# A change to a kernel

A Trainium2 kernel in Tile. Each change is traced through the code before it is run; then its result is given, and at the end why.

## The inputs

From the reference program:

~~~python
D_MODEL = 1024
BATCH = 1
SEQ = 1024
DEPTH = 1
HEAD_DIM = 64
D_MIX = D_MODEL
A_GROUPS = 4
A_WIDTH = A_GROUPS * HEAD_DIM
B_HEADS = 12
B_WIDTH = B_HEADS * HEAD_DIM
CHUNK = 128
DILATED_CONFIGS = ((128, 1), (512, 4), (2048, 16))
NUM_BUCKETS = 32
MAX_DISTANCE = 2048
D_FF = 2816
CONV_WIDTH = 3
IN_COLS = 2 * A_WIDTH + 3 * B_WIDTH
NORM_EPS = 1e-6
NEG_INF = -1e30
kernel_name = "hybrid_gmlp_dilated_attn_convffn"
_first_inputs = setup_inputs
_narrow_inputs = setup_inputs
_drawn_inputs = setup_inputs
def setup_inputs(seed: int = 0) -> dict:
    key = jax.random.key(seed)
    ks = jax.random.split(key, 20)
    f32 = jnp.float32
    def nrm(k, shape, s):
        return jax.random.normal(k, shape, f32) * s
    L = DEPTH
    return {
        "x": jax.random.normal(ks[0], (BATCH, SEQ, D_MODEL), f32),
        "norm_mix_pre": 1.0 + nrm(ks[1], (L, D_MODEL), 0.01),
        "norm_mix_post": 1.0 + nrm(ks[2], (L, D_MODEL), 0.01),
        "norm_ffn_pre": 1.0 + nrm(ks[3], (L, D_MODEL), 0.01),
        "norm_ffn_post": 1.0 + nrm(ks[4], (L, D_MODEL), 0.01),
        "w_in": nrm(ks[5], (L, D_MODEL, IN_COLS), D_MODEL ** -0.5),
        "ln_v_gain": 1.0 + nrm(ks[6], (L, A_GROUPS, HEAD_DIM), 0.01),
        "ln_v_bias": nrm(ks[7], (L, A_GROUPS, HEAD_DIM), 0.01),
        "spatial_w": nrm(ks[8], (L, A_GROUPS, CHUNK, CHUNK), CHUNK ** -0.5),
        "spatial_b": 1.0 + nrm(ks[9], (L, A_GROUPS, CHUNK), 0.01),
        "rel_bias": nrm(ks[10], (NUM_BUCKETS, B_HEADS), 0.5),
        "w_out": nrm(ks[11], (L, D_MIX, D_MODEL), D_MIX ** -0.5),
        "w_gate": nrm(ks[12], (L, D_MODEL, D_FF), D_MODEL ** -0.5),
        "w_up": nrm(ks[13], (L, D_MODEL, D_FF), D_MODEL ** -0.5),
        "conv_w": nrm(ks[14], (L, CONV_WIDTH, D_FF), CONV_WIDTH ** -0.5),
        "conv_b": nrm(ks[15], (L, D_FF), 0.01),
        "w_down": nrm(ks[16], (L, D_FF, D_MODEL), D_FF ** -0.5),
    }
def setup_inputs(seed=0):
    import zlib
    import numpy as np
    out = dict(_first_inputs(seed))
    spreads = {}
    factors = {'norm_mix_pre': 4.969,
     'norm_mix_post': 6.789,
     'norm_ffn_pre': 7.203,
     'norm_ffn_post': 8.0,
     'ln_v_gain': 8.0,
     'ln_v_bias': 8.0,
     'spatial_b': 8.0,
     'conv_b': 8.0}
    for name, (base, spread) in spreads.items():
        noise = np.random.default_rng([zlib.crc32(name.encode()), seed]).standard_normal(out[name].shape)
        drawn = base * np.exp(spread * noise) if base else spread * noise
        out[name] = __import__('jax').numpy.asarray(drawn.astype(out[name].dtype))
    for name, factor in factors.items():
        out[name] = (out[name] * factor).astype(out[name].dtype)
    return out
def setup_inputs(seed=0):
    out = dict(_narrow_inputs(seed))
    wider = {'norm_mix_post': 5.05,
     'norm_ffn_pre': 6.21,
     'norm_ffn_post': 8.51,
     'ln_v_gain': 9.23,
     'ln_v_bias': 9.01,
     'spatial_b': 7.09,
     'conv_b': 7.24}
    for name, times in wider.items():
        mean = out[name].mean()
        out[name] = (mean + times * (out[name] - mean)).astype(out[name].dtype)
    return out
def setup_inputs(seed=0):
    import zlib
    import numpy as np
    out = dict(_drawn_inputs(seed))
    spreads = {}
    factors = {}
    for name, (base, spread) in spreads.items():
        noise = np.random.default_rng([zlib.crc32(name.encode()), seed]).standard_normal(out[name].shape)
        drawn = base * np.exp(spread * noise) if base else spread * noise
        out[name] = __import__('jax').numpy.asarray(drawn.astype(out[name].dtype))
    for name, factor in factors.items():
        out[name] = (out[name] * factor).astype(out[name].dtype)
    return out
~~~

## The kernel

This version passes the check below. Parts that the changes do not touch are left out, as marked.

~~~python
import math
from collections import deque
import numpy as np
import concourse.bass as bass
import concourse.tile as tile
from concourse import mybir
from concourse.masks import make_identity
F = mybir.dt.float32
R = mybir.dt.float32r
AF = mybir.ActivationFunctionType
OP = mybir.AluOpType
AX = mybir.AxisListType
ET = mybir.EngineType
T = 1024
D = 1024
NT = T // 128
KT = D // 128
HEADS = 12
DFF = 2816
NF = DFF // 128
NP = NF // 2
EPS = 1e-6
FILL = ((0, 11), (4, 6, 3), (3, 7, 2, 4), (0, 3, 2, 1, 2))
FILL_AT = {0: ((9, 4), (4, 2, 5), (6, 2, 5, 0), (0, 1, 4, 1, 5)),
# ... lines 25 to 27 left out
FILL_FIRST = 4
WQK_HI = 'aa'
WO_HI = 'dadaddda'
WO_LO = 'pppppppd'
WO_AT = {0: (0, 1), 1: (), 2: (2, 3), 3: (4, 5), 4: (6, 7)}
L = 1152
NCOP = 128
NEG = -1e30
def build(tc, x, g1, g2, g3, g4, w_in, ln_g, ln_b, sp_w, sp_b, rel, w_out, w_gate, w_up,
          conv_w, conv_b, w_down, onehot, lnm, out):
    nc = tc.nc
    pe, act, dve, pool, sp = nc.tensor, nc.scalar, nc.vector, nc.gpsimd, nc.sync
    PSUM = bass.MemoryType.PSUM
    ENG = {"a": act, "d": dve, "p": pool}
    def split(hi, lo, src, hi_eng, lo_eng):
        if hi_eng is act:
            act.activation(hi, src, AF.Copy)
        elif hi_eng is pool:
            pool.tensor_scalar(hi, src, 1.0, None, op0=OP.mult)
        else:
            dve.tensor_copy(hi, src)
        lo_eng.tensor_sub(lo, src, hi.bitcast(F))
    def bcast(ap, n):
        return bass.AP(tensor=ap.tensor, offset=ap.offset, ap=[[0, 128], [1, n]])
    cms = {}
    def open_pool(key, **kw):
        cms[key] = tc.tile_pool(name=key, **kw)
        return cms[key].__enter__()
    def close_pool(key):
        cms.pop(key).__exit__(None, None, None)
    with tc.manual_schedule(engines={ET.PE, ET.SP}), \
            tc.tile_pool(name="const", bufs=1) as cp, \
            tc.tile_pool(name="st", bufs=24) as stp, \
            tc.tile_pool(name="dr", bufs=1, space=bass.MemoryType.DRAM) as dr, \
            tc.tile_pool(name="ps", bufs=1, space=PSUM) as ps:
        mp = open_pool("mp", bufs=32, reuse_waits="tile")
        rp = open_pool("rp", bufs=2, reuse_waits="tile")
        def bank(tag, n, nm):
            return ps.tile([128, 512], F, tag=tag, name=nm, bufs=n)
        def bS(nm):
            return bank("S", 3, nm)
        def bP(nm):
            return bank("P", 2, nm)
        def bO(nm):
            return bank("O", 1, nm)
        def bD(nm):
            return bank("D", 2, nm)
        def htile(nm, dt=R):
            return mp.tile([128, 1024], dt, tag="M", name=nm)
        def mtile(nm, dt=F):
            return mp.tile([128, 1024], dt, tag="M", name=nm)
        def raw(nm):
            return rp.tile([128, 1024], F, tag="raw", name=nm)
        def stat(nm, n=1):
            return stp.tile([128, 4], F, tag="st", name=nm)[:, :n]
        ident = cp.tile([128, 128], F, name="ident")
        make_identity(nc, ident)
        half = cp.tile([128, 1], F, name="half")
        pool.memset(half, -0.5)
        rows = raw("rows")
        cols = cp.tile([128, 100], F, name="cols")
        cw0, cb0, cbs, cg3 = 0, 66, 88, 92
        x1d = dr.tile([T, D], F, name="x1d")
        gd = dr.tile([HEADS, L], F, name="gd")
        gcop = dr.tile([HEADS, NCOP, L], F, name="gcop")
        sD = dr.tile([7, 128, NP, 512], F, name="sD")
        def rstd_of(ss, nm, n=1, width=float(D)):
            m = stat(nm + "m", n)
            pool.tensor_scalar(m, ss, 1.0 / width, EPS, op0=OP.mult, op1=OP.add)
            r = stat(nm + "r", n)
            pool.tensor_tensor(r, m, half.to_broadcast([128, n]), op=OP.pow)
            return r
        HM = {}
        def rstd_half(ss, hf, nm):
            m = stat(nm + "m%d" % hf)
            pool.tensor_scalar(m, ss[:, hf:hf + 1], 1.0 / D, HM.pop(nm) if hf else EPS, op0=OP.mult, op1=OP.add)
            if hf == 0:
                HM[nm] = m
                return None
            r = stat(nm + "r")
            pool.tensor_tensor(r, m, half, op=OP.pow)
            return r
        hT = {}
        def hTv(i, k, w):
            return hT[i // 4, k // 2, w][:, k % 2, (i % 4) * 128:(i % 4 + 1) * 128]
        V = {}
        mixT = [None] * KT
        C0 = {"q": 512, "k": 1280, "v": 2048}
        XT, RAW, WT = {}, {}, {}
# ... lines 117 to 119 left out
        def load_x(i):
            xt = sxp.tile([128, D], F, tag="x", name="x%d" % i)
            w = 512 if i == 0 else D
            for c in range(0, D, w):
                sp.dma_start(xt[:, c:c + w], x[i * 128:(i + 1) * 128, c:c + w])
            XT[i] = xt
        def load_w(key, c0, n, kp):
            r = mtile("r%d" % kp) if key == "uv" else raw("w%s%d" % (key, kp))
            v = r[:, :2 * n].rearrange("p (k c) -> p k c", k=2)
            sp.dma_start(v, w_in[kp * 256:(kp + 1) * 256, c0:c0 + n].rearrange("(k p) c -> p k c", p=128))
            RAW[key, kp] = v
        def split_w(key, n, kp, he, le):
            wp, wd = (sbp, 768) if key == "v0" else (sap, 1024)
            h = wp.tile([128, wd], R, tag="w", name="wh%s%d" % (key, kp))
            l = wp.tile([128, wd], R, tag="w", name="wl%s%d" % (key, kp))
            hv = h[:, :2 * n].rearrange("p (k c) -> p k c", k=2)
            lv = l[:, :2 * n].rearrange("p (k c) -> p k c", k=2)
            split(hv, lv, RAW[key, kp], he, le)
            WT[key, kp] = (hv, lv)
# ... lines 139 to 155 left out
        def trans_x(i):
# ... lines 157 to 162 left out
            for q in range(2):
# ... lines 164 to 167 left out
                for j in range(2):
                    pv = p[:, j * 256:(j + 1) * 256].rearrange("p (k c) -> p k c", k=2)
                    hi, lo = hT[i // 4, 2 * q + j, 0][:, :, s], hT[i // 4, 2 * q + j, 1][:, :, s]
                    split(hi, lo, pv, act, dve)
        def proj_a(key, n, i, nm, mid=None):
            p = bD(nm)
            s = slice(i * 128, (i + 1) * 128)
            for k in range(KT):
                if k == (6 if i == 0 else 4) and mid is not None:
                    mid()
                wh, wl = WT[key, k // 2]
                wh, wl = wh[:, k % 2, :], wl[:, k % 2, :]
                pe.matmul(p[:, :n], hTv(i, k, 0), wh, start=k == 0, stop=False)
                pe.matmul(p[:, :n], hTv(i, k, 0), wl, start=False, stop=False)
                pe.matmul(p[:, :n], hTv(i, k, 1), wh, start=False, stop=k == KT - 1)
            return p
# ... lines 184 to 194 left out
        def load_rows():
            sp.dma_start(rows[0:66, 0:128], conv_w.rearrange("k (f p) -> (k f) p", p=128))
            sp.dma_start(rows[66:88, 0:128], conv_b.rearrange("(f p) -> f p", p=128))
            sp.dma_start(rows[88:92, 0:128], sp_b)
            sp.dma_start(rows[92:100, 0:128], g3.rearrange("(k p) -> k p", p=128))
        def trans_rows():
            pr = bP("rowsT")
            pe.transpose(pr[:, :100], rows[:100, :128], ident[:100, :100])
            dve.tensor_copy(cols[:, :100], pr[:, :100])
# ... lines 204 to 206 left out
        U = [mtile("u0"), mtile("u1")]
        VNh = [mtile("vnh0", R), mtile("vnh1", R)]
        VNl = [mtile("vnl0", R), mtile("vnl1", R)]
        def g4v(a):
            return a.rearrange("p (g d) -> p g d", g=4)
        TM, LR = {}, {}
        def uv_a(i, p):
            c = slice((i % 4) * 256, (i % 4 + 1) * 256)
            TM[i] = tm = mtile("tm%d" % i)
            v, vc, sq = tm[:, 0:256], tm[:, 256:512], tm[:, 512:768]
            act.activation(v, p[:, 256:512], AF.Gelu_apprx_tanh)
            act.activation(U[i // 4][:, c], p[:, 0:256], AF.Gelu_apprx_tanh)
            mu = stat("mu%d" % i, 4)
            dve.tensor_reduce(mu, g4v(v), op=OP.add, axis=AX.X)
            mm = stat("mm%d" % i, 4)
            dve.tensor_scalar(mm, mu, 1.0 / 64, None, op0=OP.mult)
            dve.tensor_sub(g4v(vc), g4v(v), mm[:, :, None].to_broadcast([128, 4, 64]))
            pool.tensor_mul(sq, vc, vc)
        def uv_b(i):
            sq = TM[i][:, 512:768]
            s2 = stat("s2%d" % i, 4)
            dve.tensor_reduce(s2, g4v(sq), op=OP.add, axis=AX.X)
            LR[i] = rstd_of(s2, "ln%d" % i, 4, 64.0)
        def uv_c(i):
            vc = TM[i][:, 256:512]
            dve.tensor_mul(g4v(vc), g4v(vc), LR[i][:, :, None].to_broadcast([128, 4, 64]))
            pool.tensor_mul(vc, vc, lnt[:, 0:256])
            pool.tensor_add(vc, vc, lnt[:, 256:512])
        def uv_d(i):
            c = slice((i % 4) * 256, (i % 4 + 1) * 256)
            split(VNh[i // 4][:, c], VNl[i // 4][:, c], TM[i][:, 256:512], act, dve)
        wT = mtile("wT", R)
        def spatial_prep():
            pool.affine_select(out=sprv, in_=sprv, pattern=[[0, 4], [-1, 128]],
                               compare_op=OP.is_ge, fill=0.0, base=0, channel_multiplier=1)
            p = bP("spT")
            for g in range(4):
                pe.transpose(p[:, g * 128:(g + 1) * 128], sprv[:, g, :], ident)
            act.activation(wT[:, 0:512], p, AF.Copy)
            dve.tensor_sub(wT[:, 512:1024], p, wT.bitcast(F)[:, 0:512])
        for i in range(NT):
            if i == 0:
                load_x(2)
                norm_x(1)
            if i + 2 < NT:
                norm_x(i + 2)
            if i + 3 < NT:
                load_x(i + 3)
            if i == 0:
# ... lines 256 to 262 left out
            def mid():
                if i + 1 < NT:
                    trans_x(i + 1)
                if i >= 1:
                    uv_b(i - 1)
                if i >= 2:
                    uv_d(i - 2)
# ... lines 270 to 278 left out
        BB = []
        def bias_load():
            for c in range(3):
                b = mtile("bb%d" % c)
                sp.dma_start(b[0:32, 0:384], onehot[:, c * 384:(c + 1) * 384])
                sp.dma_start(b[0:12, 384:768], lnm[:, c * 384:(c + 1) * 384])
                sp.dma_start(b[0:32, 768:780], rel)
                BB.append(b)
        def bias_mm(c):
            b = BB[c]
            p = bS("bias%d" % c)
            pe.matmul(p[:12, :384], b[0:32, 768:780], b[0:32, 0:384], start=True, stop=True)
            dve.tensor_add(b[0:12, 384:768], p[:12, :384], b[0:12, 384:768])
        def bias_store():
            for c in range(3):
                sp.dma_start(gd[:, c * 384:(c + 1) * 384], BB[c][0:12, 384:768])
        def bias_copies(h):
            sp.dma_start(gcop[h], bass.AP(tensor=gd.tensor, offset=gd.offset + h * L, ap=[[0, NCOP], [1, L]]))
        def v_out(vg, i, p):
            for j in range(3):
                pr_ = 3 * vg + j
                if i % 4 == 0:
                    V[pr_, i // 4] = mtile("V%d_%d" % (pr_, i // 4), R)
                vt = V[pr_, i // 4].rearrange("p (t x c) -> p t x c", t=4, x=4)[:, i % 4]
                src = p[:, j * 128:(j + 1) * 128].rearrange("p (x c) -> p x c", x=2)
                act.activation(vt[:, 0:4:3, :], src, AF.Copy)
                dve.tensor_sub(vt[:, 1:3, :], src, vt.bitcast(F)[:, 0:4:3, :])
        mixT[0] = mtile("mix0")
        mixT[1] = mtile("mix1")
        def zmix(hf):
            for g in range(4):
                p = bP("z%d_%d" % (hf, g))
                gs = slice(g * 64, (g + 1) * 64)
                vh = VNh[hf].rearrange("p (c d) -> p c d", c=4)[:, :, gs]
                vl = VNl[hf].rearrange("p (c d) -> p c d", c=4)[:, :, gs]
                pz = p[:, 0:256].rearrange("p (c d) -> p c d", c=4)
                wh, wl = wT[:, g * 128:(g + 1) * 128], wT[:, 512 + g * 128:512 + (g + 1) * 128]
                pe.matmul(pz, wh, vh, start=True, stop=False)
                pe.matmul(pz, wh, vl, start=False, stop=False)
                pe.matmul(pz, wl, vh, start=False, stop=True)
                u = U[hf].rearrange("p (c d) -> p c d", c=4)[:, :, gs]
                dve.scalar_tensor_tensor(u, pz, cols[:, cbs + g:cbs + g + 1], u, op0=OP.add, op1=OP.mult)
        def amix(hf):
            for m in range(2):
                p = bP("aT%d_%d" % (hf, m))
                for c in range(4):
                    pe.transpose(p[:, c * 128:(c + 1) * 128], U[hf][:, c * 256 + m * 128:c * 256 + (m + 1) * 128], ident)
                act.activation(mixT[m][:, hf * 512:(hf + 1) * 512], p, AF.Copy)
        bias_load()
        for kp in range(4):
            load_w("v1", C0["v"] + 384, 384, kp)
            split_w("v1", 384, kp, act, dve if kp % 2 else pool)
        for i in range(NT):
            p = proj_a("v0", 384, i, "v0_%d" % i)
            v_out(0, i, p)
            if i == 0:
                uv_b(NT - 1)
                uv_d(NT - 2)
            if i == 1:
                uv_c(NT - 1)
            if i == 2:
                uv_d(NT - 1)
            if i in (1, 4):
                zmix(i // 4)
# ... lines 343 to 349 left out
        WQ, QK, BIAS, ROW = {}, {}, {}, {}
        def load_qk(h):
            r = raw("wqk%d" % h)
            rv = r.rearrange("p (k c) -> p k c", k=KT)
            for j, nm in enumerate("qk"):
                c0 = C0[nm] + h * 64
                sp.dma_start(rv[:, :, j * 64:(j + 1) * 64],
                             w_in[:, c0:c0 + 64].rearrange("(k p) c -> p k c", p=128))
            WQ[h] = []
            for s in range(2):
                wh = ap.tile([128, 512], R, tag="wqh", name="wqh%d_%d" % (h, s), bufs=4)
                wl = ap.tile([128, 512], R, tag="wql", name="wql%d_%d" % (h, s), bufs=4)
                split(wh, wl, r[:, s * 512:(s + 1) * 512], ENG[WQK_HI[s]], pool)
                WQ[h].append((wh, wl))
        def load_bias(h):
            b = ap.tile([128, T], F, tag="bias", name="bias%d" % h, bufs=2)
            for a in range(0, 128, NCOP):
                sp.dma_start(b[a:a + NCOP], bass.AP(tensor=gcop.tensor, offset=gcop.offset + h * NCOP * L + 127 - a,
                                                    ap=[[L - 1, NCOP], [1, T]]))
            BIAS[h] = b
        def proj_qk(h):
            st = {}
            def mm(hf, k, j):
                def f():
                    if k == 0 and j == 0:
                        st[hf] = bD("qk%d_%d" % (h, hf))
                    wh, wl = WQ[h][k // 4]
                    c = slice((k % 4) * 128, (k % 4 + 1) * 128)
                    w = wl[:, c] if j == 2 else wh[:, c]
                    m = hT[hf, k // 2, j == 1][:, k % 2, :]
                    pe.matmul(st[hf], w, m, start=k == 0 and j == 0, stop=k == KT - 1 and j == 2)
                    if k == KT - 1 and j == 2:
                        evac(hf)
                return f
            def evac(hf):
                if hf == 0:
                    QK[h] = tuple(ap2.tile([128, T], R, tag="qk", name="%s%d" % (n, h), bufs=4)
                                  for n in ("Q", "Kh", "Kl"))
                q, kh, kl = QK[h]
                p = st[hf]
                s = slice(hf * 512, (hf + 1) * 512)
                act.activation(kh[64:128, s], p[64:128], AF.Copy)
                act.activation(q[0:64, s], p[0:64], AF.Copy, scale=0.125)
                dve.tensor_sub(kl[64:128, s], p[64:128], kh.bitcast(F)[64:128, s])
                dve.scalar_tensor_tensor(q[64:128, s], p[0:64], 0.125, q.bitcast(F)[0:64, s],
                                         op0=OP.mult, op1=OP.subtract)
                sp.dma_start(kh.bitcast(F)[0:64, s], kh.bitcast(F)[64:128, s])
                sp.dma_start(kl.bitcast(F)[0:64, s], kl.bitcast(F)[64:128, s])
            return [mm(hf, k, j) for hf in range(2) for k in range(KT) for j in range(3)]
        fill = deque()
        def pump(n):
            for _ in range(n):
                if fill:
                    fill.popleft()()
        CH = {4: (256, 384), 5: (384, 384), 6: (384, 512), 7: (512, 512)}
        def qk_row(h, b):
            q, kh, kl = QK[h]
            w = 128 * (b + 1)
            t = ap2.tile([128, T], F, tag="row", name="row%d_%d" % (h, b), bufs=4)
            c0 = 0
            nm = 3.0e38
            for n in CH.get(b, (w,)):
                p = bS("s%d_%d_%d" % (h, b, c0))
                qs = q[:, b * 128:(b + 1) * 128]
                pe.matmul(p[:, :n], qs, kh[:, c0:c0 + n], start=True, stop=False)
                pe.matmul(p[:, :n], qs, kl[:, c0:c0 + n], start=False, stop=True)
                nn = stat("nm%d_%d_%d" % (h, b, c0))
                o = 128 * (7 - b) + c0
                dve.tensor_tensor_reduce(t[:, c0:c0 + n], p[:, :n], BIAS[h][:, o:o + n], -1.0, nm,
                                         op0=OP.add, op1=OP.min, accum_out=nn)
                nm = nn
                c0 += n
            z = stat("z%d_%d" % (h, b))
            act.activation(t[:, :w], t[:, :w], AF.Exp, bias=nm, scale=-1.0, accum_out=z)
# ... lines 424 to 427 left out
        def qk_group(h, g):
            qk_row(h, 2 * g)
            qk_row(h, 2 * g + 1)
        def tpv(h, g, nfill):
            pair, odd = divmod(h, 2)
            if h % 2 == 0 and g == 0:
                mixT[2 + pair] = mtile("mix%d" % (2 + pair))
            r0, r1 = ROW.pop((h, 2 * g)), ROW.pop((h, 2 * g + 1))
            PT = {}
            def trans(u):
                p = bP("pt%d_%d_%d" % (h, g, u))
                j = 2 * u
                n = 4 if u < g else 3
                srcs = [(r0, j), (r1, j)] + ([(r0, j + 1), (r1, j + 1)] if u < g else [(r1, j + 1)])
                for a, (r, jj) in enumerate(srcs):
                    pe.transpose(p[:, a * 128:(a + 1) * 128], r[:, jj * 128:(jj + 1) * 128], ident)
                hi = ap.tile([128, 512], R, tag="pth", name="pth%d_%d_%d" % (h, g, u), bufs=3)
                lo = ap.tile([128, 512], R, tag="ptl", name="ptl%d_%d_%d" % (h, g, u), bufs=2)
# ... lines 446 to 453 left out
            def pv(u):
                for x, t in enumerate(PT[u]):
                    for a in range(2):
                        j = 2 * u + a
                        v = V[pair, j // 4].rearrange("p (t c) -> p t c", t=4)[:, j % 4, odd * 128:(odd + 1) * 128]
                        if u == g and a == 1:
                            ov, s = o[:, 128:256], slice(256, 384)
                        else:
                            ov, s = o[:, 0:256], slice(a * 256, (a + 1) * 256)
                        pe.matmul(ov, v, t[:, s], start=j == 0 and x == 0, stop=x == 1 and j == 2 * g + 1,
                                  skip_group_check=True)
            for u in range(g):
                trans(u + 1)
                pump(nfill[2 + u])
                pv(u)
            def last():
                pv(g)
                tmp = ap.tile([128, 256], F, tag="otmp", name="ot%d_%d" % (h, g), bufs=2)
                a, b = (slice(0, 64), slice(64, 128)) if odd == 0 else (slice(64, 128), slice(0, 64))
                act.activation(tmp[a], o[b, :256], AF.Copy)
                dve.tensor_add(mixT[2 + pair][a, g * 256:(g + 1) * 256], o[a, :256], tmp[a])
# ... lines 475 to 477 left out
        load_bias(0)
        for i in range(NT):
            p = proj_a("v1", 384, i, "v1_%d" % i)
            v_out(1, i, p)
# ... lines 482 to 487 left out
        WO, MS = [], {}
        def load_wo(k):
            r = raw("wo%d" % k)
            sp.dma_start(r, w_out[k * 128:(k + 1) * 128, :])
            wh = htile("woh%d" % k)
            wl = htile("wol%d" % k)
            for s in (slice(0, 512), slice(512, 1024)):
                split(wh[:, s], wl[:, s], r[:, s], ENG[WO_HI[k]], ENG[WO_LO[k]])
            WO.append((wh, wl))
        def mix_split(i, mh, ml, ks):
            s = slice(i * 128, (i + 1) * 128)
            for k in ks:
                src = mixT[k][:, s]
                split(mh[:, k], ml[:, k], src, act if k % 2 else dve, pool if k % 2 else dve)
            MS[i] = (mh, ml)
        YP = {}
        def wout_mm(i, ks, get):
            def mm(hf, k, j):
                def f():
                    if k == 0 and j == 0:
                        YP[i, hf] = get("y%d_%d" % (i, hf))
                    m = MS[i][1 if j == 2 else 0][:, k]
                    w = WO[k][1 if j == 1 else 0][:, hf * 512:(hf + 1) * 512]
                    pe.matmul(YP[i, hf], m, w, start=k == 0 and j == 0, stop=k == KT - 1 and j == 2)
                return f
            return [mm(hf, k, j) for k in ks for hf in range(2) for j in range(3)]
# ... lines 514 to 516 left out
        fill.extend(proj_qk(1))
        last_pv = lambda: None
        for h in range(HEADS):
            if h + 1 < HEADS:
# ... lines 521 to 525 left out
            if h == HEADS - 1:
                pump(len(fill))
                fill.extend(wout_mm(0, range(KT - 1), bD))
            for g in range(4):
                if g < 3:
# ... lines 531 to 533 left out
                if h == HEADS - 2:
                    if g == 0:
                        m0 = [mtile("ms0_%d" % s, R).rearrange("p (k c) -> p k c", k=KT) for s in range(2)]
                        mix_split(0, m0[0], m0[1], range(KT - 1))
                    for k in WO_AT[g]:
                        load_wo(k)
# ... lines 540 to 545 left out
                if g == 3 and h == HEADS - 2:
                    pump(len(fill))
                    for k in WO_AT[4]:
                        load_wo(k)
        pump(len(fill))
        last_pv()
        close_pool("ag")
# ... lines 553 to 555 left out
        def btile(nm, dt=F):
            return bp.tile([128, 1024], dt, tag="b", name=nm)
        g2t = btile("g2t")
        XB, YB = {}, {}
        STG = {}
        HS = {}
        TO = (0, 1, 2, 3, 4, 6, 5, 7)
        def mix_tiles(i):
            return [btile("ms%d_%d" % (i, s), R).rearrange("p (k c) -> p k c", k=KT) for s in range(2)]
        def load_xb(i):
            xt = btile("xb%d" % i)
            sp.dma_start(xt, x[i * 128:(i + 1) * 128, :])
            XB[i] = xt
        def wout_end(i):
            y = btile("yb%d" % i)
            YB[i] = y
            pp = [YP[i, 0], YP[i, 1]]
            ss = stat("ssb%d" % i, 2)
            for hf in range(2):
                act.activation(y[:, hf * 512:(hf + 1) * 512], pp[hf], AF.Square, accum_out=ss[:, hf:hf + 1])
                r = rstd_half(ss, hf, "n2_%d" % i)
            for hf in range(2):
                s = slice(hf * 512, (hf + 1) * 512)
                dve.scalar_tensor_tensor(y[:, s], pp[hf], r, g2t[:, s], op0=OP.mult, op1=OP.mult)
            dve.tensor_add(y, y, XB[i])
            hn = XB[i]
            ss3 = stat("ssc%d" % i)
            act.activation(hn, y, AF.Square, accum_out=ss3)
            r3 = rstd_of(ss3, "n3_%d" % i)
            dve.tensor_scalar(hn, y, r3, None, op0=OP.mult)
        def store_x1(i):
            sp.dma_start(x1d[i * 128:(i + 1) * 128, :], YB[i])
        def h2_half(i, q, get):
            if i < 2:
                STG[i, q] = [mtile("stg%d_%d_%d" % (i, q, kp)).rearrange("p (k c) -> p k c", k=2)
                             for kp in range(2)]
            hn = XB[i]
# ... lines 593 to 596 left out
            for kp in range(2):
                for k in range(2):
                    kk = 4 * q + 2 * kp + k
                    act.activation(STG[i % 2, q][kp][:, k, s],
                                   p[:, (2 * kp + k) * 128:(2 * kp + k + 1) * 128],
                                   AF.Copy, scale=cols[:, cg3 + kk:cg3 + kk + 1])
        def h2_trans(i, get):
            for q in range(2):
                h2_half(i, q, get)
        def kv(t):
            return t.rearrange("p (k c) -> p k c", k=2)
        SRC = {}
        def blk(e, q, kp, m0, m1):
            return STG[e, q][kp][:, :, m0 * 128:m1 * 128]
        def hsplit(n, m0, m1):
            for kp in range(2):
                for w in range(2):
                    if (n, w, kp) not in HS:
                        nm = "hs%d_%d_%d" % (n, w, kp)
                        HS[n, w, kp] = kv(rp.tile([128, 1024], R, tag="raw", name=nm) if (n, w) == (3, 1)
                                          else mtile(nm, R))
                h, l = [HS[n, w, kp][:, :, m0 * 128:m1 * 128] for w in range(2)]
                src = SRC[kp] if n == 5 else STG[{1: (0, 0), 2: (0, 1), 4: (1, 1), 6: (0, 0), 7: (1, 0), 3: (0, 1)}[n]][kp]
                split(h, l, src[:, :, m0 * 128:m1 * 128], act, dve)
        def hs_sums(m0, m1):
            s = slice(m0 * 128, m1 * 128)
            for kp in range(2):
                if kp not in SRC:
                    SRC[kp] = kv(raw("hsum%d" % kp))
                a11, a12, a21, a22 = [blk(e, q, kp, m0, m1) for e in range(2) for q in range(2)]
                s1 = SRC[kp][:, :, s]
                dve.tensor_add(s1, a21, a22)
                dve.tensor_sub(a21, a11, a21)
                dve.tensor_sub(a11, s1, a11)
                dve.tensor_sub(a12, a12, a11)
        RW, TW, WT7 = {}, {}, {}
        def load_gu(u):
            nm, p = u
            r = wg.tile([128, KT, 2, 128], F, tag="raw", name="w%s%d" % u)
            sp.dma_start(r, (w_gate if nm == "g" else w_up)[:, p * 256:(p + 1) * 256]
                         .rearrange("(k q) (j c) -> q k j c", q=128, j=2))
            RW[u] = r
        HALF = {}
        def load_half(u):
            HALF[u] = btile("wh%s%d" % u).rearrange("p (k c) -> p k c", k=KT)
            sp.dma_start(HALF[u], (w_gate if u[0] == "g" else w_up)[:, u[1] * 256:u[1] * 256 + 128]
                         .rearrange("(k q) c -> q k c", q=128))
        def wblk(u, l, j):
            if u not in RW:
                return HALF[u][:, 4 * l:4 * l + 4, :]
            return RW[u][:, 4 * l:4 * l + 4, j, :]
        def tw(u, a):
            key = (u, a // 2)
            if key not in TW:
                TW[key] = (btile if u in U[:2] else mtile)("t%s%d_%d" % (u + (a // 2,))).rearrange("p (a k c) -> p a k c", a=2, k=4)
            return TW[key][:, a % 2]
        def tsums(u):
            pool.tensor_sub(tw(u, 0), wblk(u, 0, 1), wblk(u, 0, 0))
            dve.tensor_sub(tw(u, 1), wblk(u, 1, 1), tw(u, 0))
            dve.tensor_sub(tw(u, 2), wblk(u, 1, 1), wblk(u, 0, 1))
            pool.tensor_sub(tw(u, 3), wblk(u, 1, 0), tw(u, 1))
        def wsplit(u, n):
            if (u, 0) not in TW and n in (6, 7, 5, 4):
                tsums(u)
            src = {1: lambda: wblk(u, 0, 0), 2: lambda: wblk(u, 1, 0), 3: lambda: wblk(u, 1, 1),
                   4: lambda: tw(u, 3), 5: lambda: tw(u, 0), 6: lambda: tw(u, 1), 7: lambda: tw(u, 2)}[n]()
            t = mtile("wt%s%d_%d" % (u + (n,)), R)
            hv, lv = [t[:, w * 512:(w + 1) * 512].rearrange("p (k c) -> p k c", k=4) for w in range(2)]
            split(hv, lv, src, act, dve)
            WT7[u, n] = t
        ORDER = (1, 6, 2, 7, 5, 4, 3)
        def col(kk, f):
            return cols[:, cw0 + kk * NF + f:cw0 + kk * NF + f + 1]
        G, C, BK, TMP = {}, {}, {}, {}
        def par(t, e):
            return t.rearrange("p (j e c) -> p j e c", j=4, e=2)[:, :, e, :]
        def v3(a):
            return a.rearrange("p (j c) -> p j c", c=128)
        def temp(u, a):
            if (u, a // 2) not in TMP:
                TMP[u, a // 2] = btile("tmp%s%d_%d" % (u + (a // 2,)))
            return TMP[u, a // 2][:, (a % 2) * 512:(a % 2 + 1) * 512]
        BANKS = {"g": {"A": bS, "B": bS, "C": bS, "E": bO}, "u": {"A": bP, "B": bP, "C": bD, "E": bD}}
        KEY = {1: "A", 2: "A", 6: "B", 7: "B", 5: "C", 3: "C", 4: "E"}
        FIRST, LAST = (1, 6, 5, 4), (2, 7, 3, 4)
        def prod(u, n):
            nm, p = u
            key = KEY[n]
            first, last = n in FIRST, n in LAST
            if first:
                BK[u, key] = BANKS[nm][key]("%s%s%d" % (key, nm, p))
            b = BK[u, key]
            t = WT7.pop((u, n))
            for k in range(4):
                wh, wl = t[:, k * 128:(k + 1) * 128], t[:, 512 + k * 128:512 + (k + 1) * 128]
                hh, hl = [HS[n, w, k // 2][:, k % 2, :] for w in range(2)]
                pe.matmul(b, wh, hh, start=first and k == 0, stop=False, skip_group_check=True)
                pe.matmul(b, wh, hl, start=False, stop=False, skip_group_check=True)
                pe.matmul(b, wl, hh, start=False, stop=last and k == 3, skip_group_check=True)
            DONE.setdefault(u, set()).add(n)
            evac(u, n)
            if n == 7 and 4 in DONE[u]:
                evac(u, 4)
        DONE, CONV, LATE = {}, set(), []
        def gtile(f):
            if f not in G:
                G[f] = btile("G%d" % f)
            return G[f]
        def evac(u, n):
            nm, p = u
            b = BK[u, KEY[n]]
            if n == 1:
                act.activation(temp(u, 0), b, AF.Copy)
                return
            if n in (6, 7):
                dve.tensor_add(temp(u, n - 5), b, temp(u, 0))
                return
            if n == 4 and 7 not in DONE[u]:
                return
            if n == 2 and nm == "u" and p not in CONV:
                LATE.append((u, n))
                return
            j, e = {2: (0, 0), 5: (1, 1), 4: (0, 1), 3: (1, 0)}[n]
            t = {2: None, 5: 2, 4: 2, 3: 1}[n]
            f = 2 * p + j
            if nm == "g":
                o = par(gtile(f), e)
                if t is None:
                    act.activation(o, v3(b), AF.Copy)
                else:
                    dve.tensor_add(o, v3(b), v3(temp(u, t)))
            else:
                o = par(C[f], e)
                if t is None:
                    dve.tensor_mul(o, v3(b), o)
                else:
                    d = {5: 3, 4: 0, 3: 1}[n]
                    dve.tensor_add(temp(u, d), b, temp(u, t))
                    dve.tensor_mul(o, v3(temp(u, d)), o)
        def conv(p):
            for f in (2 * p, 2 * p + 1):
                C[f] = btile("c%d" % f)
                c, g = C[f], G[f]
                act.activation(c, g, AF.Identity, scale=col(2, f), bias=cols[:, cb0 + f:cb0 + f + 1])
                for d in (1, 2):
                    dve.scalar_tensor_tensor(c[:, d:T], g[:, 0:T - d], col(2 - d, f), c[:, d:T],
                                             op0=OP.mult, op1=OP.add)
                act.activation(c, c, AF.Gelu_apprx_tanh)
            CONV.add(p)
            while LATE:
                evac(*LATE.pop())
        def store_c(p):
            c0, c1 = C.pop(2 * p), C.pop(2 * p + 1)
            a11, a21, a12, a22 = [par(c, e) for c in (c0, c1) for e in range(2)]
            def put(n, src):
                (act if p == NP - 1 else sp).dma_start(sD[n - 1, :, p, :].rearrange("p (j c) -> p j c", c=128), src)
            put(1, a11)
            put(2, a12)
            put(4, a22)
            ta, tb = btile("Sa%d" % p), btile("Sb%d" % p)
            s1, s2, s3, s4 = [v3(t[:, a * 512:(a + 1) * 512]) for t in (ta, tb) for a in range(2)]
            pool.tensor_add(s1, a21, a22)
            pool.tensor_sub(s2, s1, a11)
            pool.tensor_sub(s3, a11, a21)
            pool.tensor_sub(s4, a12, s2)
            for n, t in ((5, s1), (6, s2), (7, s3), (3, s4)):
                put(n, t)
        SF, WR, TS, ST, TT_, XL, SS, X, YG = {}, {}, {}, {}, {}, {}, {}, {}, {}
        DORD = (1, 2, 6, 7, 5, 3, 4)
        NL = 5
        STEPS = [(n, p) for n in DORD for p in range(NP)]
        def load_d(n, p, early):
            nm = "sf%d_%d" % (n, p)
            t = mtile(nm)[:, 0:512] if early else qp.tile([128, 512], F, tag="sf", name=nm, bufs=5)
            sp.dma_start(t, sD[n - 1, :, p, :])
            SF[n, p] = t
            if n in (1, 2):
                f = 2 * p + n - 1
                WR[f] = mtile("wd%d" % f)
                sp.dma_start(WR[f], w_down[f * 128:(f + 1) * 128, :])
        def dblk(p, j, h):
            return WR[2 * p + j][:, h * 512:(h + 1) * 512]
        def split_s(n, p):
            ST[n, p] = t = mtile("s%d_%d" % (n, p), R)
            split(t[:, 0:512], t[:, 512:1024], SF.pop((n, p)), act, dve)
        def split_t(n, p):
            t = mtile("t%d_%d" % (n, p), R)
            hi, lo = t[:, 0:512], t[:, 512:1024]
            if n in (5, 7):
                src = qp.tile([128, 512], F, tag="tm", name="tm%d_%d" % (n, p), bufs=2)
# ... lines 787 to 790 left out
            elif n == 5:
                dve.tensor_sub(src, dblk(p, 0, 1), dblk(p, 0, 0))
            else:
                src = TS[p]
            split(hi, lo, src, act, dve)
            TT_[n, p] = t
        def tsum_d(n, p):
            if n == 1:
                TS[p] = qp.tile([128, 512], F, tag="ts", name="ts%d" % p, bufs=NP)
                dve.tensor_sub(TS[p], dblk(p, 0, 1), dblk(p, 0, 0))
            elif n == 2:
                dve.tensor_sub(TS[p], dblk(p, 1, 1), TS[p])
            elif n == 3:
                dve.tensor_sub(TS[p], dblk(p, 1, 0), TS[p])
        SETA, SETB = (bS, bS, bS, bO), (bP, bP, bD, bD)
        DSET = {1: SETA, 2: SETA, 6: SETB, 7: SETB, 5: SETA, 3: SETA, 4: SETB}
        BD = {}
        def mm_d(n, p, m, first, last):
            if first and n in FIRST:
                BD[n, m] = DSET[n][m]("d%d_%d" % (n, m))
            b = BD[n, m]
            st, tt = ST[n, p], TT_[n, p]
            s = slice(m * 128, (m + 1) * 128)
            sh, sl, th, tl = st[:, :512][:, s], st[:, 512:][:, s], tt[:, :512], tt[:, 512:]
            for q, (l, r) in enumerate(((sh, th), (sh, tl), (sl, th))):
                pe.matmul(b, l, r, start=first and n in FIRST and q == 0, stop=last and n in LAST and q == 2,
                          skip_group_check=True)
        def xt(k, m):
            if (k, m) not in X:
                X[k, m] = qp.tile([128, 512], F, tag="x", name="x%s_%d" % (k, m), bufs=16)
            return X[k, m]
        def square(i, hf, y):
            if i not in SS:
                SS[i] = stat("ssd%d" % i, 2)
            jk = mtile("jk%d_%d" % (i, hf))[:, :512]
            act.activation(jk, y, AF.Square, accum_out=SS[i][:, hf:hf + 1])
        def gain(hf, y):
            pool.tensor_mul(y, y, YG["g4"][:, hf * 512:(hf + 1) * 512])
        def rstd_d(i):
            m = stat("n4m%d" % i, 1)
            pool.tensor_tensor(m, SS[i][:, 0:1], SS[i][:, 1:2], op=OP.add)
            return rstd_of(m, "n4_%d" % i)
        def load_x1(i):
            t = mtile("x1_%d" % i)
            sp.dma_start(t, x1d[i * 128:(i + 1) * 128, :])
            XL[i] = t
        def final(i, ys):
            r = rstd_d(i)
            for hf, y in enumerate(ys):
                s = slice(hf * 512, (hf + 1) * 512)
                dve.scalar_tensor_tensor(y, y, r, XL[i][:, s], op0=OP.mult, op1=OP.add)
                sp.dma_start(out[i * 128:(i + 1) * 128, s], y)
# ... lines 843 to 847 left out
            elif n == 2:
                act.activation(xt("12", m), b, AF.Copy)
            elif n == 6:
                BD[7, m] = b
                dve.tensor_add(xt("6", m), b, xt("1", m))
            elif n == 7:
                dve.tensor_add(xt("1", m), b, xt("1", m))
            elif n == 5:
                BD[3, m] = b
                dve.tensor_add(xt("5", m), b, xt("1", m))
            elif n == 3:
                dve.tensor_add(xt("6", m), b, xt("6", m))
            elif n == 4:
                y = xt("1", m)
                dve.tensor_add(y, b, y)
        LL, LS = 5, 3
        def ahead_l(x, early=False):
            if x < len(STEPS):
                load_d(*STEPS[x], early)
        def ahead_s(x):
            if x < len(STEPS):
                split_s(*STEPS[x])
                split_t(*STEPS[x])
                n, p = STEPS[x]
                if n in (2, 3) or (n == 1 and p >= LS + 2):
                    tsum_d(n, p)
        U = [(nm, p) for p in range(NP) for nm in "gu"]
        SEQ = [(u, n) for u in U[:3] for n in (1, 2)] + [(u, 4) for u in U[:2]]
        SEQ += [(u, n) for u in U[:2] for n in (6, 7, 5, 3)] + [(U[2], n) for n in (6, 7, 5, 4, 3)]
        SEQ += [(u, n) for u in U[3:] for n in ORDER]
        LOOK = 3
        mix_split(0, m0[0], m0[1], [KT - 1])
        load_xb(0)
        sp.dma_start(g2t, bcast(g2, D))
        load_xb(1)
        for f in wout_mm(0, [KT - 1], bD):
            f()
        wout_end(0)
        mt = mix_tiles(1)
        mix_split(1, mt[0], mt[1], range(KT))
        for c in range(1, NT):
            i = TO[c]
            if c + 1 < NT:
                mt = mix_tiles(TO[c + 1])
                mix_split(TO[c + 1], mt[0], mt[1], range(KT))
            if c == 5:
                load_gu(U[0])
                load_gu(U[1])
            if c == 6:
                load_half(U[2])
                hsplit(1, 0, 2)
                hsplit(2, 0, 2)
                hs_sums(0, 2)
            for x_, f in enumerate(wout_mm(i, range(KT), bS if c % 2 else bD)):
                if x_ == 42:
                    h2_trans(TO[c - 1], bP)
                    store_x1(TO[c - 1])
                    if c + 1 < NT:
                        load_xb(TO[c + 1])
                    if c == 6:
                        hsplit(1, 2, 4)
                        hsplit(2, 2, 4)
                f()
            wout_end(i)
        for j in range(2):
            wsplit(*SEQ[j])
        hs_sums(2, 3)
        for j in range(2, LOOK):
            wsplit(*SEQ[j])
        loaded = 2
        LS_ = len(SEQ)
        PRE = {LS_ - 5: lambda: [ahead_l(x, True) for x in range(2)], LS_ - 3: lambda: [ahead_l(x, True) for x in range(2, LL)],
               LS_ - 2: lambda: [ahead_s(x) for x in range(LS)]}
        for j, (u, n) in enumerate(SEQ):
            if j == 0:
                tsums(U[0])
            if j == 1:
                tsums(U[1])
            if j == 4:
                h2_trans(NT - 1, bD)
                store_x1(NT - 1)
                for a in (4, 6, 7):
                    hsplit(a, 0, 3)
                hsplit(4, 3, 4)
                hs_sums(3, 4)
                hsplit(6, 3, 4)
                hsplit(7, 3, 4)
                hsplit(5, 0, 4)
                hsplit(3, 0, 4)
            if j + LOOK < len(SEQ):
                wsplit(*SEQ[j + LOOK])
                if SEQ[j + LOOK][1] == 3 and loaded < len(U):
                    load_gu(U[loaded])
                    loaded += 1
            if j in PRE:
                PRE[j]()
            prod(u, n)
            if n == 3 and u[0] == "g":
                conv(u[1])
            if n == 7 and u[0] == "g" and u[1] > 0:
                store_c(u[1] - 1)
        store_c(NP - 1)
        for key in ("bg", "wg", "rp"):
            close_pool(key)
        qp = open_pool("qp", bufs=1, reuse_waits="tile")
        late = [p for p in range(LS + 2)]
        for x_, (n, p) in enumerate(STEPS):
            ahead_l(x_ + LL)
            ahead_s(x_ + LS)
            if x_ >= 4 and late and n == 1:
                tsum_d(1, late.pop(0))
            if n == 4 and p >= NP - NL:
                continue
            for m in range(4):
                mm_d(n, p, m, p == 0, p == NP - 1)
                if p == NP - 1:
                    evac_d(n, m)
            if n == 3 and p == 0:
                YG["g4"] = mtile("g4t")
                sp.dma_start(YG["g4"], bcast(g4, D))
            if n == 3 and p in (2, 4, 6, 8):
                m = (p - 2) // 2
                square(2 * m, 0, xt("12", m))
                gain(0, xt("12", m))
                square(2 * m + 1, 1, xt("5", m))
                gain(1, xt("5", m))
            if n == 4 and p < 4:
# ... lines 975 to 982 left out
        for m in range(4):
# ... lines 984 to 989 left out
            final(i, (xt("1", m), xt("5", m)))
            if i + 4 < NT:
                load_x1(i + 4)
        close_pool("qp")
# ... lines 994 to 1009 left out
_INS = ["x", "norm_mix_pre", "norm_mix_post", "norm_ffn_pre", "norm_ffn_post", "w_in", "ln_v_gain",
        "ln_v_bias", "spatial_w", "spatial_b", "rel_bias", "w_out", "w_gate", "w_up", "conv_w",
        "conv_b", "w_down"]
_SHAPES = {"x": (T, D), "norm_mix_pre": (D,), "norm_mix_post": (D,), "norm_ffn_pre": (D,),
           "norm_ffn_post": (D,), "w_in": (D, 2816), "ln_v_gain": (256,), "ln_v_bias": (256,),
           "spatial_w": (4, 128, 128), "spatial_b": (4, 128), "rel_bias": (32, 12), "w_out": (D, D),
           "w_gate": (D, DFF), "w_up": (D, DFF), "conv_w": (3, DFF), "conv_b": (DFF,), "w_down": (DFF, D)}
def kernel(**inputs):
    import concourse.bacc as bacc
# ... lines 1019 to 1024 left out
    for name, a in arrays.items():
        args.append(nc.dram_tensor(name, a.shape, mybir.dt.from_np(a.dtype), kind="ExternalInput").ap())
    o = nc.dram_tensor("out_0", (T, D), F, kind="ExternalOutput").ap()
    with tile.TileContext(nc, schedule_with_timeline_sim=True) as tc:
        build(tc, *args, o)
    r = run_bass_kernel_spmd(nc, [arrays], core_ids=[0])
    return r.results[0]["out_0"].reshape(1, T, D)
~~~

## The check

Each version is built for the chip and then run in the instruction-level simulator with its race detector on. The run must end, and the outputs must be finite and agree with the reference within bounds. A version can fail by a data race, a semaphore race, a deadlock, NaN or inf, wrong values, a read of memory that it has not written, or a refusal by the build. The simulator fills memory that was never written with NaN and refuses most reads of bytes that still belong to an earlier tile. Tile gives a tile its slot at its first write; tiles of one tag take their slots in the order in which the code first writes them, while other ready work may be reordered; a deadlock over slots is found when the kernel is built.

## Change 1, to the kernel above

~~~diff
--- before.py
+++ after.py
@@ -637,18 +637,19 @@
                          .rearrange("(k q) (j c) -> q k j c", q=128, j=2))
             RW[u] = r
         HALF = {}
-        def load_half(u):
-            HALF[u] = btile("wh%s%d" % u).rearrange("p (k c) -> p k c", k=KT)
-            sp.dma_start(HALF[u], (w_gate if u[0] == "g" else w_up)[:, u[1] * 256:u[1] * 256 + 128]
+        def load_half(u, j):
+            HALF[u, j] = btile("wh%s%d_%d" % (u + (j,))).rearrange("p (k c) -> p k c", k=KT)
+            c0 = u[1] * 256 + j * 128
+            sp.dma_start(HALF[u, j], (w_gate if u[0] == "g" else w_up)[:, c0:c0 + 128]
                          .rearrange("(k q) c -> q k c", q=128))
         def wblk(u, l, j):
-            if u not in RW:
-                return HALF[u][:, 4 * l:4 * l + 4, :]
+            if (u, j) in HALF:
+                return HALF[u, j][:, 4 * l:4 * l + 4, :]
             return RW[u][:, 4 * l:4 * l + 4, j, :]
         def tw(u, a):
             key = (u, a // 2)
             if key not in TW:
-                TW[key] = (btile if u in U[:2] else mtile)("t%s%d_%d" % (u + (a // 2,))).rearrange("p (a k c) -> p a k c", a=2, k=4)
+                TW[key] = (btile if u == U[0] else mtile)("t%s%d_%d" % (u + (a // 2,))).rearrange("p (a k c) -> p a k c", a=2, k=4)
             return TW[key][:, a % 2]
         def tsums(u):
             pool.tensor_sub(tw(u, 0), wblk(u, 0, 1), wblk(u, 0, 0))
@@ -713,7 +714,7 @@
                 return
             if n == 4 and 7 not in DONE[u]:
                 return
-            if n == 2 and nm == "u" and p not in CONV:
+            if nm == "u" and p not in CONV:
                 LATE.append((u, n))
                 return
             j, e = {2: (0, 0), 5: (1, 1), 4: (0, 1), 3: (1, 0)}[n]
@@ -744,7 +745,7 @@
                 act.activation(c, c, AF.Gelu_apprx_tanh)
             CONV.add(p)
             while LATE:
-                evac(*LATE.pop())
+                evac(*LATE.pop(0))
         def store_c(p):
             c0, c1 = C.pop(2 * p), C.pop(2 * p + 1)
             a11, a21, a12, a22 = [par(c, e) for c in (c0, c1) for e in range(2)]
@@ -872,8 +873,8 @@
                 if n in (2, 3) or (n == 1 and p >= LS + 2):
                     tsum_d(n, p)
         U = [(nm, p) for p in range(NP) for nm in "gu"]
-        SEQ = [(u, n) for u in U[:3] for n in (1, 2)] + [(u, 4) for u in U[:2]]
-        SEQ += [(u, n) for u in U[:2] for n in (6, 7, 5, 3)] + [(U[2], n) for n in (6, 7, 5, 4, 3)]
+        HEAD = "1a 1b 2a 1c 2b 2c 4a 6a 6b 7a 5a 7b 3a 4b 6c 5b 5c 7c 3b 4c 3c".split()
+        SEQ = [(U["abc".index(x[1])], int(x[0])) for x in HEAD]
         SEQ += [(u, n) for u in U[3:] for n in ORDER]
         LOOK = 3
         mix_split(0, m0[0], m0[1], [KT - 1])
@@ -894,49 +895,57 @@
                 load_gu(U[0])
                 load_gu(U[1])
             if c == 6:
-                load_half(U[2])
+                load_half(U[2], 0)
                 hsplit(1, 0, 2)
                 hsplit(2, 0, 2)
                 hs_sums(0, 2)
-            for x_, f in enumerate(wout_mm(i, range(KT), bS if c % 2 else bD)):
-                if x_ == 42:
-                    h2_trans(TO[c - 1], bP)
-                    store_x1(TO[c - 1])
-                    if c + 1 < NT:
-                        load_xb(TO[c + 1])
-                    if c == 6:
-                        hsplit(1, 2, 4)
-                        hsplit(2, 2, 4)
+            for f in wout_mm(i, range(KT), bS if c % 2 else bD):
                 f()
-            wout_end(i)
-        for j in range(2):
+            if c < 6:
+                wout_end(i)
+            else:
+                with tc.high_priority(400):
+                    wout_end(i)
+            if c + 1 < NT:
+                h2_trans(TO[c - 1], bP)
+                store_x1(TO[c - 1])
+                load_xb(TO[c + 1])
+            if c == 6:
+                hsplit(1, 2, 4)
+                hsplit(2, 2, 4)
+        for j in range(LOOK):
             wsplit(*SEQ[j])
-        hs_sums(2, 3)
-        for j in range(2, LOOK):
-            wsplit(*SEQ[j])
-        loaded = 2
+        loaded = 3
         LS_ = len(SEQ)
-        PRE = {LS_ - 5: lambda: [ahead_l(x, True) for x in range(2)], LS_ - 3: lambda: [ahead_l(x, True) for x in range(2, LL)],
+        PRE = {LS_ - 5: lambda: [ahead_l(x, True) for x in range(2)],
+               LS_ - 3: lambda: [ahead_l(x, True) for x in range(2, LL)],
                LS_ - 2: lambda: [ahead_s(x) for x in range(LS)]}
         for j, (u, n) in enumerate(SEQ):
-            if j == 0:
+            if j == 1:
+                with tc.high_priority(400):
+                    h2_trans(TO[NT - 2], bD)
+                store_x1(TO[NT - 2])
                 tsums(U[0])
-            if j == 1:
-                tsums(U[1])
+                hs_sums(2, 3)
+                hsplit(4, 0, 3)
+            if j == 2:
+                load_half(U[2], 1)
+                hsplit(6, 0, 3)
+                hsplit(7, 0, 3)
             if j == 4:
-                h2_trans(NT - 1, bD)
+                with tc.high_priority(400):
+                    h2_trans(NT - 1, bD)
                 store_x1(NT - 1)
-                for a in (4, 6, 7):
-                    hsplit(a, 0, 3)
                 hsplit(4, 3, 4)
                 hs_sums(3, 4)
                 hsplit(6, 3, 4)
                 hsplit(7, 3, 4)
+                tsums(U[1])
                 hsplit(5, 0, 4)
                 hsplit(3, 0, 4)
             if j + LOOK < len(SEQ):
                 wsplit(*SEQ[j + LOOK])
-                if SEQ[j + LOOK][1] == 3 and loaded < len(U):
+                if SEQ[j + LOOK][1] == 3 and SEQ[j + LOOK][0] != U[2] and loaded < len(U):
                     load_gu(U[loaded])
                     loaded += 1
             if j in PRE:
@@ -944,7 +953,7 @@
             prod(u, n)
             if n == 3 and u[0] == "g":
                 conv(u[1])
-            if n == 7 and u[0] == "g" and u[1] > 0:
+            if n == 4 and u[0] == "g" and u[1] > 0:
                 store_c(u[1] - 1)
         store_c(NP - 1)
         for key in ("bg", "wg", "rp"):
~~~

### Trace

1. The hunks, in order.
 - `load_half(u, j)` and `wblk` now key `HALF` by `(u, j)`. `tw` takes `btile` (tag "b") only for U[0], and `mtile` (tag "M") otherwise.
 - `evac` defers every "u" product that reaches the test while `p not in CONV` into `LATE`, not only n=2. `LATE` is drained from the front.
 - `SEQ` begins with a 21-entry `HEAD` string for a=("g",0), b=("u",0), c=("g",1).
 - Mix loop: the transposes and `store_x1` move after `wout_end`, and trips 6 and 7 get high priority. The transpose of `TO[6]` moves into the product loop.
 - `loaded = 3`. The `tsums`, `hs_sums` and `hsplit` calls move among j = 1, 2 and 4.
 - `store_c` is called after n=4 instead of n=7.

2. `HALF` and `RW`. Does c get all its weights without `RW[c]`? `load_half(U[2], 0)` runs at c == 6 and `load_half(U[2], 1)` at j == 2. 1c has index 3, so it is split at j=0 through `wblk(u, 0, 0)`. 2c has index 5 and is split at j=2 through `wblk(u, 1, 0)`. Both read half 0. The first read of half 1 is `tsums(c)`, from the `wsplit` of 6c (index 14) at j=11. The names `(U[2],0)` and `(U[2],1)` exist in time, and `wblk` tests `HALF` first.
 The condition `SEQ[j + LOOK][0] != U[2]` gives `load_gu(U[3])` at 3a (index 12, j=9) and `load_gu(U[4])` at 3b (index 18, j=15). The first split of U[3] is index 21 at j=18, after its load. At the 3 of U[3], U[5] is loaded, and so on to the end. Covered.

3. `tsums`. For a it is called at j=1, and the first consumer is 4a (index 6), split at j=3. For b it is called at j=4, and the first consumer is 6b (index 8), split at j=5. The guard `(u, 0) not in TW` prevents a second call. The TW keys are consistent, since `tw` creates a tile once per key.

4. Activations. With `TO = (0,1,2,3,4,6,5,7)`, trip c=6 transposes TO[5]=6 after `wout_end`, then runs `hsplit(1,2,4)` and `hsplit(2,2,4)`. These read the STG[0,*] blocks for tokens 4 and 6, both transposed by then. Trip 7 skips the transpose because `c + 1 < NT` is false. Token tile 5 comes at j=1, before `hs_sums(2, 3)`, which needs tiles 4 and 5. Tile 7 comes at j=4, before `hs_sums(3, 4)`.
 Could `hs_sums` destroy data that `hsplit(1)` or `hsplit(2)` needs? The sums write a21, a11 and a12. `hsplit(1,…)` and `hsplit(2,…)` cover blocks 0–1 before `hs_sums(0,2)` and blocks 2–3 at the end of trip 6, before j=1. `hsplit(4)` reads a22, which the sums leave alone. `hsplit(6)` and `hsplit(7)` for blocks 0–2 follow `hs_sums(2,3)`. 4a at j=6 follows `hsplit(4, 3, 4)`, and 6a at j=7 follows the splits of j=4. The body of `h2_half` is partly left out, so its slice s is taken as unchanged.

5. PSUM slots over the head, with S=3, P=2, O=1, D=2 and PE in written order. 1a takes S and 1b takes P. The transposes of j=1 use D. 2a ends a's A bank. 1c takes S. 2b goes to `LATE`, so its P bank stays held. 2c frees c's A bank. 4a takes O and holds it until 7a. 6a takes S and 6b the second P. 7a evacuates B, then 4. 5a takes S. 7b is a final add into a bank already held. 3a ends C, and `conv(0)` drains (b,2). Nothing on PE between 2b and 3a needs a third P bank, so the held bank closes no cycle. 4b and 5b take the two D banks. 6c and 5c take S.

6. `LATE` order and scope. By the time 4b, 5b and 3b are evacuated, `CONV` holds 0, so only (b,2) was ever deferred. For p ≥ 1 the g unit, ending in n=3 with `conv`, precedes its u unit. `pop(0)` and `pop()` therefore give the same result on one element.

7. Dependences between the evacuations, unit by unit. `evac` for n=1 writes `temp(u, 0)`. n=6 and n=7 run `dve.tensor_add(temp(u, n - 5), b, temp(u, 0))`, writing temps 1 and 2. The other entries read `t = {2: None, 5: 2, 4: 2, 3: 1}[n]`. So 5 and 4 need 7 to have come first, and 3 needs 6.
 - Unit a: 1, 2, 4, 6, 7, 5, 3. The early 4 is caught by `if n == 4 and 7 not in DONE[u]: return` and redone after 7. 5 comes after 7 and 3 after 6.
 - Unit b: 1, 2, 6, 7, 4, 5, 3. Every read follows its write. 4 puts its sum in temp 0 after 6 and 7 have read that, 5 puts its sum in temp 3, and 3 updates temp 1 in place.
 - Unit c, from the string "… 4b 6c 5b 5c 7c 3b 4c 3c": 1, 2, 6, 5, 7, 4, 3. Here 5 comes before 7.

8. Is 5c caught by some deferral? At index 16, `prod(c, 5)` puts 5 in `DONE[c]` and calls `evac(c, 5)`. n is not 1, 6 or 7. The guard on missing 7 tests only `n == 4`. The `LATE` test needs `nm == "u"`, and c is ("g",1). Control reaches `dve.tensor_add(o, v3(b), v3(temp(u, t)))` with t=2, f=3, e=1.
 Who wrote `temp(c, 2)`? Its key is `(c, 1)` in `TMP`. 1c touched `temp(c,0)` and 6c `temp(c,1)`, both under key `(c, 0)`. So `temp(c, 2)` calls `btile("tmpg1_1")` at that moment, and the first access to the new tile is a read. The only writer of that half is `evac(c, 7)` at index 17, traced after it, so the tracked dependence is at best write-after-read. No priority can put the write first.
 The string decodes as `int(x[0])` = 5 and `"abc".index("c")` = 2, so this is not a misreading. The old head had c as 6, 7, 5, 4, 3, and `ORDER` also keeps 7 before 5.

9. Could the read happen to find good values? The tile has no first write, so no slot content belongs to it. The bytes are either unwritten or those of an earlier tag-"b" tile. Even if a value were delivered, G3's odd half would lack the sum of products 1, 6 and 7.

10. `store_c`. After 4c (index 19), `store_c(0)` pops C[0] and C[1]. The last u0 evacuation is 3b (index 18), traced before it. For later p the u unit of p−1 is wholly earlier. This closes on `C.pop` following the final `dve.tensor_mul(o, …)`.

11. Weighing. The transposes, weight halves, bank holds and `LATE` changes close on the quoted lines. The pool sizes of tags "b" and "raw" are left out, so slot pressure cannot be totalled. The fault at 5c is certain on every schedule: a VectorE add reads `temp(("g",1), 2)` before any instruction has written it. The forecast is a failure by a read of memory never written. Less likely names for the same spot are NaN spreading onward or a refusal while tracing.

Verdict before the run: it reads memory that it has not written, or goes out of bounds (chance of passing: 3 in 100).

### Result

The version read memory that it had not written, or went out of bounds.

~~~text
RuntimeError: Attempt to read data for sbuf tensor tmpg1_1_6761 (id: 1206) accessed memory that's potentially conflicting with
  - tmpg0_1_6618 (line 557, 
~~~

## Trying a fix

Steps 7 and 8 found this: `5c` reads `temp(("g",1), 2)`, the tile `tmpg1_1_6761` (id 1206), before `7c` writes it. The bytes still belong to `tmpg0_1_6618`, to which "line 557" belongs before the message is cut. Swapping both entries supplies the write.

~~~diff
--- before.py
+++ after.py
@@ -874,5 +874,5 @@
                     tsum_d(n, p)
         U = [(nm, p) for p in range(NP) for nm in "gu"]
-        HEAD = "1a 1b 2a 1c 2b 2c 4a 6a 6b 7a 5a 7b 3a 4b 6c 5b 5c 7c 3b 4c 3c".split()
+        HEAD = "1a 1b 2a 1c 2b 2c 4a 6a 6b 7a 5a 7b 3a 4b 6c 5b 7c 5c 3b 4c 3c".split()
         SEQ = [(U["abc".index(x[1])], int(x[0])) for x in HEAD]
         SEQ += [(u, n) for u in U[3:] for n in ORDER]
~~~

With `7c` at index 16, its add writes `temp(c, 2)` before `5c` and `4c` read it; units a and b were already in order. The B bank of c ends before its C bank opens, so S needs no more banks. `tw` for c holds its first tile one split longer, and four weight tiles still fit the 32 slots of tag "M". The failing version got past the build. A second fault hidden behind this read remains the main risk. Chance of passing: 87 in 100.

The patched version passed the check.

The patched version passes, which confirms the swap in the simulator; it was not run on a chip. The patch cures the fault: `7c` now writes the half that `5c` adds. All other entries of `HEAD` keep their order, and the rest of the change stands; only the place of `5c` ahead of `7c` is given up. The other hunks passed together, and no run tested one of them alone.

## Why change 1 failed

The deciding rule is that most reads of bytes still belonging to an earlier tile are refused, as this one was. The check states it, and the order of use comes from the code. Before the change, the old head had "6, 7, 5, 4, 3" for unit c and `ORDER` keeps 7 before 5, so every read had its writer first.

A chip would be harmed too: by the code's arithmetic, the add would take other bytes in place of the sum of products 1, 6 and 7, giving wrong columns of G3 (not run).

The trace in hindsight. Step 8 decided it, on the list of reads and writes in step 7; both hold.

Step 9 left open whether the bytes were unwritten or an earlier tile's; the message settles it for the latter, so the "memory never written" of step 11 fits the new tile and not the bytes under it. The words "The tile has no first write" in step 9 hold only up to `5c`, since `7c` writes the tile afterwards. The pass of the patched version settles the doubt of step 11 on slot pressure for that version, and agrees with what steps 2 to 6 and 10 concluded, in the simulator. Step 4 rested on the left-out part of `h2_half`. Step 11 left slot pressure open over left-out pool sizes, though `rp`, one of the two pools with tag "raw", is printed with `bufs=2`.

To carry over. When a hand-written schedule reorders products that share temporaries, list for each unit which temp every entry writes and reads, and check that a deferral guard covers every entry moved ahead of its writer.
